# A change to a kernel

A Trainium2 kernel in raw Bass for eight cores. Each change is traced through the code before it is run; then its result is given, and at the end why.

## The inputs

From the reference program:

~~~python
D_MODEL = 1024
BATCH = 8
SEQ = 2048
DEPTH = 2
MIX_WIDTH = D_MODEL // 2
RET_HEADS = 4
RET_V_DIM = MIX_WIDTH // RET_HEADS
RET_QK_DIM = RET_V_DIM // 2
RET_CHUNK = 128
SC_WIDTH = MIX_WIDTH
SC_KERNEL = 3
CF_WIDTH = MIX_WIDTH
CF_KERNEL = 31
N_BRANCH = 3
D_FF = int(round(8 * D_MODEL / 3 / 256)) * 256
FFN_KERNEL = 3
ROPE_BASE = 10000.0
EPS = 1e-6
IN_SIZES = [RET_HEADS * RET_QK_DIM, RET_HEADS * RET_QK_DIM, MIX_WIDTH, MIX_WIDTH,
            SC_WIDTH, SC_WIDTH, SC_WIDTH, CF_WIDTH, CF_WIDTH, N_BRANCH * D_MODEL]
IN_WIDTH = sum(IN_SIZES)
def setup_inputs(seed: int = 0) -> dict:
    key = jax.random.key(seed)
    ks = jax.random.split(key, 20)
    f32 = jnp.float32
    def w(k, shape, fan_in):
        return jax.random.normal(k, shape, f32) * (fan_in ** -0.5)
    def gain(k, shape):
        return 1.0 + 0.02 * jax.random.normal(k, shape, f32)
    def small(k, shape):
        return 0.01 * jax.random.normal(k, shape, f32)
    L = DEPTH
    return {
        "x": jax.random.normal(ks[0], (BATCH, SEQ, D_MODEL), f32),
        "norm_mix_pre": gain(ks[1], (L, D_MODEL)),
        "norm_mix_post": gain(ks[2], (L, D_MODEL)),
        "norm_ffn_pre": gain(ks[3], (L, D_MODEL)),
        "norm_ffn_post": gain(ks[4], (L, D_MODEL)),
        "w_in": w(ks[5], (L, D_MODEL, IN_WIDTH), D_MODEL),
        "w_ret_out": w(ks[6], (L, MIX_WIDTH, D_MODEL), MIX_WIDTH),
        "sc_conv_w": w(ks[7], (L, SC_KERNEL, SC_WIDTH), SC_KERNEL),
        "w_sc_out": w(ks[8], (L, SC_WIDTH, D_MODEL), SC_WIDTH),
        "cf_conv_w": w(ks[9], (L, CF_KERNEL, CF_WIDTH), CF_KERNEL),
        "cf_conv_b": small(ks[10], (L, CF_WIDTH)),
        "cf_ln_g": gain(ks[11], (L, CF_WIDTH)),
        "cf_ln_b": small(ks[12], (L, CF_WIDTH)),
        "w_cf_out": w(ks[13], (L, CF_WIDTH, D_MODEL), CF_WIDTH),
        "w_o": w(ks[14], (L, D_MODEL, D_MODEL), D_MODEL),
        "w_up": w(ks[15], (L, D_MODEL, 2 * D_FF), D_MODEL),
        "ffn_conv_w": w(ks[16], (L, FFN_KERNEL, 2 * D_FF), FFN_KERNEL),
        "w_down": w(ks[17], (L, D_FF, D_MODEL), D_FF),
    }
~~~

## The kernel

This version passes the check below. Parts that the changes do not touch are left out, as marked.

~~~python
import numpy as np
import concourse.bass as bass
import concourse.mybir as mybir
from concourse.bass_utils import run_bass_kernel_spmd
F32 = mybir.dt.float32
BF16 = mybir.dt.bfloat16
AF = mybir.ActivationFunctionType
ALU = mybir.AluOpType
D = 1024
SEQ = 2048
NL = 2
NFF = 22
# ... lines 13 to 15 left out
PV_MIXPRE, PV_FFNPRE, PV_SCW, PV_CFW, PV_CFB, PV_LNG, PV_LNB, PV_FGW, PV_FVW = 0, 8, 16, 28, 156, 160, 164, 168, 234
NPV = 300
# ... lines 18 to 22 left out
def weight_blocks():
    blocks = [("q", 8, 512), ("k", 8, 512), ("v", 8, 512), ("g", 8, 512)]
    blocks += [("cf%d" % j, 8, 256) for j in range(4)]
# ... lines 26 to 36 left out
def prep_layer_stream(inp, l):
# ... lines 38 to 46 left out
    for j in range(4):
        s = slice(j * 128, (j + 1) * 128)
        parts["sc%d" % j] = np.concatenate([w_in[:, 1536:2048][:, s], w_in[:, 2048:2560][:, s], w_in[:, 2560:3072][:, s]], axis=1)
        parts["cf%d" % j] = np.concatenate([w_in[:, 3072:3584][:, s], w_in[:, 3584:4096][:, s]], axis=1)
# ... lines 51 to 53 left out
    for f in range(8):
        s = slice(f * 128, (f + 1) * 128)
# ... lines 56 to 62 left out
    for j in range(NFF):
        s = slice(j * 128, (j + 1) * 128)
# ... lines 65 to 74 left out
def prep_pv(inp, l):
# ... lines 76 to 85 left out
    pv[:, PV_CFB:PV_CFB + 4] = fm(inp["cf_conv_b"][l], 4)
# ... lines 87 to 116 left out
class Sem:
    def __init__(self, nc, name):
# ... lines 119 to 121 left out
        self.at = {}
    def inc(self, key, by=1):
        self.n += by
        self.at[key] = self.n
        return by
    def note(self, key):
        self.at[key] = self.n
    def count(self, key):
        return self.at.get(key, 0)
class Sketch:
    def wait_ge(self, *a):
        return self
    def then_inc(self, *a):
        return self
# ... lines 136 to 139 left out
class Eng:
# ... lines 141 to 143 left out
    def wait_ge(self, sem, key):
        v = sem.count(key)
        if self.past.get(sem.name, 0) < v:
            self.past[sem.name] = v
            self.e.wait_ge(sem.h, v)
class Banks:
    def __init__(self, first):
        self.first = first
        self.at = {}
# ... lines 153 to 168 stand in the diff
    x_d = nc.dram_tensor("x", [SEQ, D], F32, kind="ExternalInput").ap()
    wst_d = nc.dram_tensor("wst", [NL, 128, WCOLS], F32, kind="ExternalInput").ap()
    pv_d = nc.dram_tensor("pv", [128, NL, NPV], F32, kind="ExternalInput").ap()
    gbc_d = nc.dram_tensor("gbc", [NL, 4, 128, D], F32, kind="ExternalInput").ap()
    cst_d = nc.dram_tensor("cst", [128, NCST], F32, kind="ExternalInput").ap()
# ... lines 174 to 179 left out
    PV = nc.alloc_sbuf_tensor("PVt", [128, NL, NPV], F32)
# ... lines 181 to 183 left out
    ONEC = nc.alloc_sbuf_tensor("ONEC", [128, 128], BF16)
# ... lines 185 to 194 left out
    PS = nc.alloc_psum_tensor("PS", [128, 8, 512], F32)
    ARENA = nc.alloc_sbuf_tensor("arena", [128, 105 * 512], BF16)
    def place(kb, shape, dtype):
        n = int(np.prod(shape))
        o = int(kb * 512)
        a = ARENA[:, o:o + n * (2 if dtype == F32 else 1)]
        if dtype == F32:
            a = a.bitcast(F32)
        if len(shape) == 1:
            return a
        if len(shape) == 2:
            return a.rearrange("p (a b) -> p a b", a=shape[0])
        return a.rearrange("p (a b c) -> p a b c", a=shape[0], b=shape[1])
    ART, AST, ACFT = place(0, [4, 1024], BF16), place(8, [4, 1024], BF16), place(16, [4, 1024], BF16)
    QT, KT, QXT = place(24, [2, 1024], BF16), place(28, [2, 1024], BF16), place(32, [2, 1024], BF16)
    ROPE = [place(66, [2, 512], F32), place(36, [2, 512], F32)]
    T1, T2 = [place(40 + 2 * i, [512], F32) for i in range(2)], [place(44 + 2 * i, [512], F32) for i in range(2)]
    CX, SB = [place(48 + 2 * i, [512], F32) for i in range(2)], [place(48 + 2 * i, [512], F32) for i in range(2)]
    VB, SG = [place(52 + i, [512], BF16) for i in range(2)], [place(54 + i, [512], BF16) for i in range(2)]
    KZ, SMK = [place(56 + i, [256], BF16) for i in range(2)], [place(58 + i, [512], BF16) for i in range(2)]
# ... lines 215 to 221 stand in the diff
    MT = place(24, [8, 1024], BF16)
    SGM = [place(40 + 2 * i, [512], F32) for i in range(3)]
    MM_, TM = [place(46 + 2 * i, [512], F32) for i in range(2)], [place(50 + 2 * i, [512], F32) for i in range(2)]
    WD, ACTT = place(0, [NFF, 1024], BF16), place(44, [NFF, 1024], BF16)
    ACC = [[place(88 + 8 * i + 4 * gv, [1024], F32) for gv in range(2)] for i in range(2)]
    PN = {"f": [place(76 + 4 * i, [1024], F32) for i in range(2)], "m": [place(88 + 4 * i, [1024], F32) for i in range(2)]}
    HN = {"f": [place(84 + 2 * i, [1024], BF16) for i in range(2)], "m": [place(96 + 2 * i, [1024], BF16) for i in range(2)]}
    SQ = {"f": [place(72 + 2 * i, [1024], BF16) for i in range(2)], "m": [place(100 + 2 * i, [1024], BF16) for i in range(2)]}
# ... lines 230 to 237 left out
    for i, (s, name) in enumerate(stream):
        size = 2 * offs[name][1] * offs[name][2]
        if top + size > RING_B:
            top = 0
        lies.append((top, top + size))
        over.append(max([j for j in range(i) if lies[j][0] < top + size and lies[j][1] > top], default=-1))
        top += size
# ... lines 245 to 249 left out
    with nc.cleanup_on_exit():
        cst_in, pv_in, wd_in = Sem(nc, "cst_in"), Sem(nc, "pv_in"), Sem(nc, "wd_in")
        gpost_in, gpre_in = Sem(nc, "gpost_in"), Sem(nc, "gpre_in")
        x_in = [Sem(nc, "x_in%d" % i) for i in range(8)]
# ... lines 254 to 256 left out
        sh_in = [Sem(nc, "sh_in%d" % i) for i in range(4)]
        pre_mm, qk_mm, ret_mm, sc_mm = Sem(nc, "pre_mm"), Sem(nc, "qk_mm"), Sem(nc, "ret_mm"), Sem(nc, "sc_mm")
        cf_mm, ln_mm, mrg_mm, y_mm, up_mm = Sem(nc, "cf_mm"), Sem(nc, "ln_mm"), Sem(nc, "mrg_mm"), Sem(nc, "y_mm"), Sem(nc, "up_mm")
        pre_act, ret_act, sc_act, cf_act = Sem(nc, "pre_act"), Sem(nc, "ret_act"), Sem(nc, "sc_act"), Sem(nc, "cf_act")
# ... lines 261 to 263 left out
        cf_dve, ln_dve, mrg_dve, post_dve = Sem(nc, "cf_dve"), Sem(nc, "ln_dve"), Sem(nc, "mrg_dve"), Sem(nc, "post_dve")
        up_dve = Sem(nc, "up_dve")
        pre_pool, post_pool, ret_pool, up_pool = Sem(nc, "pre_pool"), Sem(nc, "post_pool"), Sem(nc, "ret_pool"), Sem(nc, "up_pool")
        sems = [cst_in, pv_in, wd_in, gpost_in, gpre_in, *x_in, *rope_in, *ring_in, *out_sent, *sh_in,
                pre_mm, qk_mm, ret_mm, sc_mm, cf_mm, ln_mm, mrg_mm, y_mm, up_mm,
                pre_act, ret_act, sc_act, cf_act, ln_act, mrg_act, post_act, up_act,
                cst_dve, pre_dve, qk_dve, ret_dve, sc_dve, cf_dve, ln_dve, mrg_dve, post_dve, up_dve,
                pre_pool, post_pool, ret_pool, up_pool, ln_pool]
        banks = Banks((cst_in, "none"))
        def bank(key):
            return PS[:, banks.at[key], :]
        def pair(key):
            b = banks.at[key]
            return PS[:, b:b + 2, :].rearrange("p a b -> p (a b)")
        def bank_b(key):
            return PS[:, banks.at[key], :].bitcast(BF16)[:, 0:512]
        def bank_w(key):
            return PS[:, banks.at[key], :].bitcast(BF16)
        HS = [0, 2, 1, 3]
        def tensor_prog(pe):
# ... lines 284 to 288 left out
            def transposes(s, sub, t, spare=None):
                k = (s, sub, t)
                if spare is None:
                    b, free = banks.take(("tr",) + k, pre_act, k + ("ht",))
                    pe.wait_ge(*free)
                else:
                    banks.at[("tr",) + k] = spare
# ... lines 296 to 303 left out
            def qk(s):
                for pt in range(2):
                    for which in ("q", "k"):
# ... lines 307 to 309 left out
                        for c in range(2):
                            for half in range(2):
                                key = (s, which, pt, c, half)
                                b, free = banks.take(("qk",) + key, qk_dve, key)
                                pe.wait_ge(*free)
                                for kc in range(8):
                                    t = pe.e.matmul(PS[:, b, :], lhsT=W[:, kc, half * 256 + c * 128:half * 256 + (c + 1) * 128],
# ... lines 317 to 322 left out
            def ret_front(s, i):
                l, hf = s % 2, s // 2
                n = hf * 8 + i
                tok = slice(i * 128, (i + 1) * 128)
# ... lines 327 to 330 left out
                b, free = banks.take(("v",) + k, ret_act, k + ("v",))
                pe.wait_ge(*free)
                for kc in range(8):
                    t = pe.e.matmul(PS[:, b, :], lhsT=HT[:, kc, tok], rhs=Wv[:, kc, :], start=kc == 0, stop=kc == 7)
                t.then_inc(ret_mm.h, ret_mm.inc(k + ("v",)))
                block_ready(s, "g")
                b, free = banks.take(("g",) + k, ret_act, k + ("g",))
                pe.wait_ge(*free)
                for kc in range(8):
                    t = pe.e.matmul(PS[:, b, :], lhsT=HT[:, kc, tok], rhs=Wg[:, kc, :], start=kc == 0, stop=kc == 7)
                t.then_inc(ret_mm.h, ret_mm.inc(k + ("g",)))
                b, free = banks.take(("kt",) + k, ret_dve, k + ("kz",))
                pe.wait_ge(*free)
# ... lines 344 to 347 left out
                for ab in range(2):
                    b, free = banks.take(("s%d" % ab,) + k, ret_dve, k + ("sm%d" % ab,))
                    pe.wait_ge(*free)
                for h in range(4):
                    o = HS[h]
                    rows = slice((h % 2) * 64, (h % 2) * 64 + 64)
                    t = pe.e.matmul(bank(("s%d" % (o // 2),) + k)[:, (o % 2) * 128:(o % 2) * 128 + 128],
                                    lhsT=KT[rows, h // 2, tok], rhs=QT[rows, h // 2, tok], start=True, stop=True)
                t.then_inc(ret_mm.h, ret_mm.inc(k + ("s",)))
            def ret_out(s, i):
                l, hf = s % 2, s // 2
                n = hf * 8 + i
# ... lines 360 to 366 stand in the diff
                if n > 0:
                    pe.wait_ge(ret_dve, before(s, i) + ("rb",))
                    pe.wait_ge(qk_dve, (s, "qx", i // 4))
                for h in range(4):
                    o = HS[h]
                    rows = slice((h % 2) * 64, (h % 2) * 64 + 64)
                    out = bank(("o%d" % (o // 2),) + k)[:, (o % 2) * 128:(o % 2) * 128 + 128]
                    t = pe.e.matmul(out, lhsT=SMK[i % 2][:, o * 128:(o + 1) * 128], rhs=VB[i % 2][:, h * 128:(h + 1) * 128],
                                    start=True, stop=n == 0)
                    if n > 0:
                        t = pe.e.matmul(out, lhsT=QXT[rows, h // 2, tok], rhs=RB[rows, l, h // 2, :], start=False, stop=True)
                t.then_inc(ret_mm.h, ret_mm.inc(k + ("o",)))
                if n < 15:
                    b, free = banks.take(("kv",) + k, ret_dve, k + ("rs",))
                    pe.wait_ge(*free)
                    pe.wait_ge(ret_dve, k + ("kz",))
                    for p in range(2):
                        t = pe.e.matmul(PS[:, b, p * 256:(p + 1) * 256], lhsT=KZ[i % 2][:, p * 128:(p + 1) * 128],
                                        rhs=VB[i % 2][:, p * 256:(p + 1) * 256], start=True, stop=True)
                    t.then_inc(ret_mm.h, ret_mm.inc(k + ("kv",)))
            def ret_tail(s, i):
                k = (s, i)
                b, free = banks.take(("at",) + k, ret_act, k + ("art",))
                pe.wait_ge(*free)
                pe.wait_ge(ret_dve, k + ("aa",))
                for k4 in range(4):
                    t = pe.e.transpose(out=bank_b(("at",) + k)[:, k4 * 128:(k4 + 1) * 128],
# ... lines 394 to 409 stand in the diff
                for pt in range(2):
                    for c in range(3):
                        key = (s, j, pt, c)
                        b, free = banks.take(("sc",) + key, sc_dve if c == 2 else sc_act, key)
                        pe.wait_ge(*free)
                        for kc in range(8):
                            t = pe.e.matmul(PS[:, b, :], lhsT=W[:, kc, c * 128:(c + 1) * 128],
# ... lines 417 to 419 left out
            def sc_tail(s, j):
                for pt in range(2):
                    key = (s, j, pt, "u")
                    b, free = banks.take(("sc",) + key, sc_dve, key)
                    pe.wait_ge(*free)
                    pe.wait_ge(sc_dve, (s, j, 1, 2))
                    for t3 in range(3):
                        t = pe.e.matmul(PS[:, b, :], lhsT=DGS[j % 2][:, t3, :], rhs=PJ[j % 2][:, pt * 512 + t3:pt * 512 + t3 + 512],
# ... lines 428 to 436 left out
            def cf_front(s, j, pt):
                W = ring(s, "cf%d" % j)
                block_ready(s, "cf%d" % j)
                for c in range(2):
                    key = (s, j, pt, c)
                    b, free = banks.take(("cf",) + key, cf_dve, (s, j, pt))
                    if c == 1:
                        banks.freed[b] = (cf_act, key)
                    pe.wait_ge(*free)
                    for kc in range(8):
                        t = pe.e.matmul(PS[:, b, :], lhsT=W[:, kc, c * 128:(c + 1) * 128],
                                        rhs=HT[:, kc, pt * 512:(pt + 1) * 512], start=kc == 0, stop=kc == 7)
# ... lines 449 to 467 stand in the diff
                    b, free = banks.take(("ln",) + key, ln_act if what == "m" else ln_dve, (s, "msq") if what == "m" else (s, "var"), 2)
                    for f in free:
                        pe.wait_ge(*f)
# ... lines 471 to 477 stand in the diff
                for f in range(8):
                    W = ring(s, "gb%d" % f)
                    Wg = W[:, 0, 0:3072].rearrange("p (k n) -> p k n", n=384)
                    Wb = W[:, 0, 3072:4608].rearrange("p (k n) -> p k n", n=384)
                    block_ready(s, "gb%d" % f)
                    for pt in range(2):
                        sl = slice(pt * 512, (pt + 1) * 512)
                        for br in range(3):
                            key = (s, f, pt, br)
                            b, free = banks.take(("mg",) + key, mrg_act, key)
                            pe.wait_ge(*free)
                            for kc in range(8):
                                t = pe.e.matmul(PS[:, b, :], lhsT=Wg[:, kc, br * 128:(br + 1) * 128], rhs=HT[:, kc, sl],
                                                start=kc == 0, stop=kc == 7)
                            t.then_inc(mrg_mm.h, mrg_mm.inc(key + ("g",)))
                            b, free = banks.take(("my",) + key, mrg_dve, key)
                            pe.wait_ge(*free)
                            if br == 0:
                                pe.wait_ge(ret_act, (s, 7, "art"))
# ... lines 497 to 500 left out
                            for k4 in range(4):
                                t = pe.e.matmul(PS[:, b, :], lhsT=Wb[:, k4, br * 128:(br + 1) * 128], rhs=AB[br][:, k4, sl],
# ... lines 503 to 505 left out
            def wo(s):
                for t in range(8):
                    k = (s, "f", t)
                    pe.wait_ge(mrg_dve, (s, 7, t // 4, 2, "mt"))
                    b, free = banks.take(("y",) + k, post_dve, k + ("t",), 2)
                    for f in free:
                        pe.wait_ge(*f)
                    for h in range(2):
                        Wo = ring(s, "wo%d" % h)
                        block_ready(s, "wo%d" % h)
                        for kc in range(8):
                            y = pe.e.matmul(PS[:, b + h, :], lhsT=MT[:, kc, t * 128:(t + 1) * 128], rhs=Wo[:, kc, :],
# ... lines 518 to 523 left out
            def up(s):
                def take(j):
                    at = []
                    for gv in range(2):
                        b, free = banks.take(("up", s, j, gv), up_dve, (s, j, gv), 2)
                        for f in free:
                            pe.wait_ge(*f)
                        at.append(b)
                    return at
                def half(at, j, gv, pt):
                    W = ring(s, "up%d" % j)
                    for kc in range(8):
                        u = pe.e.matmul(PS[:, at[gv] + pt, :], lhsT=W[:, kc, gv * 128:(gv + 1) * 128],
# ... lines 537 to 541 left out
                at = [take(0), take(1)]
                spare = [at[1][0] + 1, at[1][1] + 1, at[1][0] + 1]
# ... lines 544 to 546 left out
                half(at[0], 0, 0, 0)
                half(at[0], 0, 1, 0)
                transposes(s, "f", late[0], spare[0])
                block_ready(s, "up1")
                half(at[1], 1, 0, 0)
                transposes(s, "f", late[1], spare[1])
                half(at[1], 1, 1, 0)
# ... lines 554 to 556 left out
                for j in range(2):
                    for gv in range(2):
                        half(at[j], j, gv, 1)
                for j in range(2, NFF):
                    block_ready(s, "up%d" % j)
                    at = take(j)
                    for gv in range(2):
                        for pt in range(2):
                            half(at, j, gv, pt)
            def down(s):
                for t in range(8):
                    k = (s + 1, "m", t)
                    b, free = banks.take(("y",) + k, post_dve, k + ("t",), 2)
                    for f in free:
# ... lines 571 to 573 left out
                    for h in range(2):
                        for kc in range(NFF):
                            y = pe.e.matmul(PS[:, b + h, :], lhsT=ACTT[:, kc, t * 128:(t + 1) * 128], rhs=WD[:, kc, h * 512:(h + 1) * 512],
# ... lines 577 to 579 left out
                        transposes(s + 1, "m", t - LAG["f"])
                y_mm.note(("down", s))
            pe.wait_ge(cst_dve, "idb")
            for t in range(8 - LAG["f"]):
                transposes(0, "m", t)
# ... lines 585 to 591 stand in the diff
                wo(s)
                up(s)
                down(s)
        def scalar_prog(act):
            def square_y(k):
# ... lines 597 to 599 left out
                act.e.activation(out=SQ[k[1]][t % 2], in_=pair(("y",) + k), func=AF.Square, scale=1.0 / 32.0,
                                 accum_out=NRM[:, 0, t:t + 1]).then_inc(post_act.h, post_act.inc(k))
            def square_x(k):
                s, sub, t = k
                if s in (0, 2) and sub == "m":
                    act.wait_ge(x_in[t], s)
# ... lines 606 to 608 left out
                act.e.activation(out=HN[sub][t % 2], in_=X[:, t, :], func=AF.Square, scale=1.0 / 32.0,
# ... lines 610 to 627 left out
            def ret_front(s, i):
# ... lines 629 to 631 left out
                act.e.activation(out=VB[i % 2], in_=bank(("v",) + k), func=AF.Copy).then_inc(ret_act.h, ret_act.inc(k + ("v",)))
                act.wait_ge(ret_mm, k + ("g",))
                act.wait_ge(ret_dve, (s, i - 2, "aa"))
                act.e.activation(out=SG[i % 2], in_=bank(("g",) + k), func=AF.Silu).then_inc(ret_act.h, ret_act.inc(k + ("g",)))
            def ret_norm(s, i):
                k = (s, i)
                act.wait_ge(ret_dve, k + ("nmr",))
                for h in range(4):
                    o = HS[h]
                    a = act.e.activation(out=ON[i % 2][:, h * 128:(h + 1) * 128],
                                         in_=bank(("o%d" % (o // 2),) + k)[:, (o % 2) * 128:(o % 2) * 128 + 128],
                                         func=AF.Identity, scale=SM[:, 4 + h:5 + h], bias=SM[:, 12 + h:13 + h])
                a.then_inc(ret_act.h, ret_act.inc(k + ("on",)))
            def ret_tail(s, i):
                k = (s, i)
                act.wait_ge(ret_mm, k + ("at",))
                act.e.activation(out=ART[:, :, i * 128:(i + 1) * 128], in_=bank_b(("at",) + k).rearrange("p (k n) -> p k n", n=128),
                                 func=AF.Copy).then_inc(ret_act.h, ret_act.inc(k + ("art",)))
            def sc_front(s, j):
                for pt in range(2):
# ... lines 652 to 654 left out
                    act.e.activation(out=BJ[j % 2][:, pt * 512:(pt + 1) * 512], in_=bank(("sc",) + key + (0,)), func=AF.Copy
# ... lines 656 to 658 left out
                    act.e.activation(out=CX[pt], in_=bank(("sc",) + key + (1,)), func=AF.Copy
                                     ).then_inc(sc_act.h, sc_act.inc(key + (1,)))
            def cf_front(s, j, pt):
                key = (s, j, pt, 1)
                act.wait_ge(cf_mm, key)
# ... lines 664 to 681 stand in the diff
                act.e.activation(out=RSTD, in_=pair(("ln", s, "m")), func=AF.Square).then_inc(ln_act.h, ln_act.inc((s, "msq")))
            def ln_root(s):
                act.wait_ge(ln_dve, (s, "var"))
                act.e.activation(out=RSTD, in_=RSTD, func=AF.Ln).then_inc(ln_act.h, ln_act.inc((s, "log")))
                act.wait_ge(ln_act, (s, "log"))
                act.e.activation(out=RSTD, in_=RSTD, func=AF.Exp, scale=-0.5).then_inc(ln_act.h, ln_act.inc((s, "rstd")))
            def ln_silu(s, j):
                l = s % 2
                act.wait_ge(ln_pool, (s, j))
                act.e.activation(out=ACFT[:, j, :], in_=LNT[j % 2], func=AF.Silu, scale=PV[:, l, PV_LNG + j:PV_LNG + j + 1],
                                 bias=PV[:, l, PV_LNB + j:PV_LNB + j + 1]).then_inc(ln_act.h, ln_act.inc((s, "c", j)))
            def merge(s):
                for f in range(8):
                    for pt in range(2):
                        for br in range(3):
# ... lines 697 to 699 left out
                            act.e.activation(out=SGM[br], in_=bank(("mg",) + key), func=AF.Tanh, scale=0.5).then_inc(mrg_act.h, mrg_act.inc(key))
            def up(s):
                l, hf = s % 2, s // 2
                for j in range(NFF):
                    for gv, col in ((0, PV_FGW), (1, PV_FVW)):
# ... lines 705 to 708 left out
                        a = act.e.activation(out=ACC[j % 2][gv], in_=pair(("up",) + key), func=AF.Copy, scale=PV[:, l, c:c + 1])
# ... lines 710 to 713 left out
                    act.e.activation(out=ACC[j % 2][0], in_=ACC[j % 2][0], func=AF.Silu).then_inc(up_act.h, up_act.inc((s, j, "s")))
            for t in range(8):
                square_x((0, "m", t))
                if t >= 1:
                    evict((0, "m", t - 1))
# ... lines 719 to 733 stand in the diff
                for j in range(4):
                    if j < 3:
                        sc_front(s, j + 1)
                    ln_silu(s, j)
                merge(s)
# ... lines 739 to 741 left out
        def vector_prog(dve):
# ... lines 743 to 769 left out
            def qk(s):
                for pt in range(2):
                    dve.wait_ge(rope_in[pt], s)
                    rp = ROPE[pt]
                    for which in ("q", "k"):
                        dst = QT if which == "q" else KT
                        for c in range(2):
                            key = (s, which, pt, c)
                            dve.wait_ge(qk_mm, key + (0,))
                            dve.e.tensor_tensor(out=T1[c], in0=bank(("qk",) + key + (0,)), in1=rp[:, 0, :], op=ALU.mult
                                                ).then_inc(qk_dve.h, qk_dve.inc(key + (0,)))
                            dve.wait_ge(qk_mm, key + (1,))
                            dve.e.tensor_tensor(out=T2[c], in0=bank(("qk",) + key + (1,)), in1=rp[:, 1, :], op=ALU.mult
# ... lines 783 to 786 left out
                            if which == "q":
                                dve.wait_ge(qk_dve, (s, "rope", which, pt, c))
                                for r4 in range(4):
                                    cs = slice(pt * 512 + r4 * 128, pt * 512 + (r4 + 1) * 128)
# ... lines 791 to 793 left out
            def ret_front(s, i):
# ... lines 795 to 803 left out
                for ab in range(2):
                    dve.e.tensor_tensor(out=SMK[i % 2][:, ab * 256:(ab + 1) * 256], in0=bank(("s%d" % ab,) + k)[:, 0:256],
                                        in1=dmask[:, ab * 256:(ab + 1) * 256], op=ALU.mult
                                        ).then_inc(ret_dve.h, ret_dve.inc(k + ("sm%d" % ab,)))
            def ret_state(s, i):
# ... lines 809 to 811 left out
                if n < 15:
# ... lines 813 to 817 left out
                    for p in range(2):
                        for jj in range(2):
                            rows = slice(jj * 64, (jj + 1) * 64)
                            t = dve.e.scalar_tensor_tensor(
                                out=RS[rows, l, p, :], in0=RS[rows, l, p, :], scalar=CST[rows, C_GC + p:C_GC + p + 1],
                                in1=bank(("kv",) + k)[rows, p * 256 + jj * 128:p * 256 + (jj + 1) * 128], op0=ALU.mult, op1=ALU.add)
# ... lines 824 to 828 left out
                dve.wait_ge(ret_act, (s, i - 1, "on"))
                for h in range(4):
                    o = HS[h]
                    t = dve.e.bn_stats(out=SM[:, 40 + h * 6:46 + h * 6],
                                       in_=bank(("o%d" % (o // 2),) + k)[:, (o % 2) * 128:(o % 2) * 128 + 128])
# ... lines 834 to 838 left out
            def ret_norm(s, i):
# ... lines 840 to 845 left out
                dve.wait_ge(ret_act, k + ("on",))
                dve.wait_ge(ret_act, k + ("g",))
                dve.wait_ge(ret_mm, (s, i - 2, "at"))
                dve.e.tensor_tensor(out=AA[i % 2], in0=ON[i % 2], in1=SG[i % 2], op=ALU.mult).then_inc(ret_dve.h, ret_dve.inc(k + ("aa",)))
            def sc_front(s, j):
# ... lines 851 to 858 left out
                for t3 in range(3):
                    c = PV_SCW + j * 3 + t3
                    dve.e.tensor_scalar(out=DGS[j % 2][:, t3, :], in0=ident_f, scalar1=PV[:, l, c:c + 1], scalar2=None, op0=ALU.mult)
                for pt in range(2):
# ... lines 863 to 865 left out
                    dve.e.tensor_tensor(out=P[:, 2 + pt * 512:2 + (pt + 1) * 512], in0=bank(("sc",) + key + (2,)), in1=CX[pt], op=ALU.mult
# ... lines 867 to 869 left out
            def sc_tail(s, j):
                for pt in range(2):
# ... lines 872 to 874 left out
                    dve.e.tensor_tensor(out=AST[:, j, pt * 512:(pt + 1) * 512], in0=bank(("sc",) + key + ("u",)),
                                        in1=BJ[j % 2][:, pt * 512:(pt + 1) * 512], op=ALU.mult
                                        ).then_inc(sc_dve.h, sc_dve.inc(key + ("u",)))
            def cf_taps(s):
                l = s % 2
                dve.wait_ge(cf_mm, (s - 1, 3, 1, "u"))
                dve.wait_ge(qk_dve, (s, "rope", "k", 1, 1))
                for j in range(4):
                    w = PV[:, l, PV_CFW + j * 32:PV_CFW + (j + 1) * 32]
                    t = dve.e.tensor_tensor(out=WT[:, j], in0=CST[:, C_DL:C_DL + 32].unsqueeze(1).to_broadcast([128, 32, 32]),
                                            in1=w.unsqueeze(2).to_broadcast([128, 32, 32]), op=ALU.mult)
                t.then_inc(cf_dve.h, cf_dve.inc((s, "wt")))
            def cf_front(s, j, pt):
                l, hf = s % 2, s // 2
                if pt == 0:
                    dve.e.memset(G[:, j, 1054:1056], 0.0)
                    if hf == 0:
                        dve.e.memset(G[:, j, 0:30], 0.0)
                    else:
                        dve.e.tensor_copy(out=G[:, j, 0:30], in_=GH[:, l, j, :])
                key = (s, j, pt)
                dve.wait_ge(cf_mm, key + (0,))
                dve.wait_ge(cf_act, key + (1,))
                dve.e.scalar_tensor_tensor(out=G[:, j, 30 + pt * 512:30 + (pt + 1) * 512], in0=SB[pt], scalar=1.0, in1=bank(("cf",) + key + (0,)),
                                           op0=ALU.add, op1=ALU.mult).then_inc(cf_dve.h, cf_dve.inc(key))
                if pt == 1:
                    dve.wait_ge(cf_dve, (s, j, 1))
                    dve.e.tensor_copy(out=GH[:, l, j, :], in_=G[:, j, 1024:1054]).then_inc(cf_dve.h, cf_dve.inc((s, j, "gh")))
            def ln_var(s):
                dve.wait_ge(ln_mm, (s, "e2"))
                dve.wait_ge(ln_act, (s, "msq"))
                dve.e.scalar_tensor_tensor(out=RSTD, in0=pair(("ln", s, "e2")), scalar=EPS, in1=RSTD, op0=ALU.add, op1=ALU.subtract
                                           ).then_inc(ln_dve.h, ln_dve.inc((s, "var")))
            def ln_center(s, j):
# ... lines 909 to 915 stand in the diff
                        m = MM_[pt]
                        for br in range(3):
                            key = (s, f, pt, br)
                            dve.wait_ge(mrg_mm, key + ("y",))
                            dve.wait_ge(mrg_act, key)
                            out = m if br == 0 else TM[br - 1]
                            dve.e.scalar_tensor_tensor(out=out, in0=SGM[br], scalar=1.0, in1=bank(("my",) + key), op0=ALU.add, op1=ALU.mult
# ... lines 923 to 930 left out
            def halos(s):
                l = s % 2
                w = PV[:, l, PV_FGW:PV_FGW + 6 * NFF].rearrange("p (g j t) -> p g j t", g=2, t=3)
# ... lines 934 to 943 left out
            def up(s):
# ... lines 945 to 948 left out
                for j in range(NFF):
                    for gv, col in ((0, PV_FGW), (1, PV_FVW)):
# ... lines 951 to 954 left out
                        dve.e.scalar_tensor_tensor(out=acc[:, 1:1024], in0=u[:, 0:1023], scalar=PV[:, l, c + 1:c + 2], in1=acc[:, 1:1024],
                                                   op0=ALU.mult, op1=ALU.add).then_inc(up_dve.h, up_dve.inc(key + (1,)))
                        dve.wait_ge(up_dve, key + (1,))
                        v = dve.e.scalar_tensor_tensor(out=acc[:, 2:1024], in0=u[:, 0:1022], scalar=PV[:, l, c:c + 1], in1=acc[:, 2:1024],
# ... lines 959 to 970 left out
            dve.e.memset(ONEC[:], 1.0 / 512.0).then_inc(cst_dve.h, cst_dve.inc("idb"))
            for t in range(8):
                pre((0, "m", t))
            dve.wait_ge(pv_in, "pv")
            for s in range(NS):
                if s >= 2:
# ... lines 977 to 987 stand in the diff
                sc_front(s, 0)
                for j in range(4):
                    if j < 3:
                        sc_front(s, j + 1)
                    ln_center(s, j)
# ... lines 993 to 997 left out
        def pool_prog(pool):
            loaded = [0]
            def used(i):
# ... lines 1001 to 1007 left out
                if name.startswith("cf"):
                    return cf_mm, ("block", i)
# ... lines 1010 to 1014 left out
            def load(i):
                s, name = stream[i]
                o, kc, n = offs[name]
                lo, hi = lies[i]
                if over[i] >= 0:
                    pool.wait_ge(*used(over[i]))
                if i >= 8:
                    pool.wait_ge(*used(i - 8))
                pool.e.dma_start(out=RING[:, lo // 2:hi // 2].rearrange("p (a b) -> p a b", b=512),
                                 in_=wst_d[s % 2, :, o:o + kc * n].rearrange("p (a b) -> p a b", b=512)
                                 ).then_inc(ring_in[i % 8].h, ring_in[i % 8].inc(i, 16))
            def load_after(done):
                while loaded[0] < len(stream) and max(over[loaded[0]], loaded[0] - 8) <= done:
                    load(loaded[0])
                    loaded[0] += 1
            def root(dst, src, n, sem, key, eps=EPS):
                pool.e.tensor_scalar(out=dst, in0=src, scalar1=eps, scalar2=None, op0=ALU.add).then_inc(sem.h, sem.inc(key + ("eps",)))
                pool.wait_ge(sem, key + ("eps",))
                pool.e.tensor_tensor(out=dst, in0=dst, in1=HALF[:, 0:n], op=ALU.pow).then_inc(sem.h, sem.inc(key))
# ... lines 1034 to 1041 left out
            def boundary(s, sub):
                for t in range(8):
                    root_y((s, sub, t))
                    if s < NS and t >= 1:
                        root_x((s, sub, t - 1))
                if s < NS:
# ... lines 1048 to 1053 stand in the diff
            for s in range(NS):
                load_after(block_no[(s, "q")])
                load_after(block_no[(s, "k")])
                for i in range(8):
                    pool.wait_ge(ret_dve, (s, i, "mv"))
# ... lines 1059 to 1061 left out
                for j in range(4):
                    load_after(block_no[(s, "sc%d" % j)])
                    pool.wait_ge(ln_dve, (s, "d", j))
                    pool.wait_ge(ln_act, (s, "rstd"))
                    pool.e.tensor_tensor(out=LNT[j % 2], in0=LNT[j % 2], in1=RSTD, op=ALU.mult).then_inc(ln_pool.h, ln_pool.inc((s, j)))
# ... lines 1067 to 1086 left out
        def sync_prog(sp):
            def x_load(s, t):
                n = s // 2 * 8 + t
                sp.e.dma_start(out=X[:, t, :], in_=x_d[n * 128:(n + 1) * 128, :]).then_inc(x_in[t].h, x_in[t].inc(s, 16))
            def gains(s, sub):
                if sub == "f":
                    sp.e.dma_start(out=GPOST[:], in_=gbc_d[s % 2, 1]).then_inc(gpost_in.h, gpost_in.inc((s, sub), 16))
                    sp.e.dma_start(out=GPRE[:], in_=gbc_d[s % 2, 2]).then_inc(gpre_in.h, gpre_in.inc((s, sub), 16))
                    return
                if s > 0:
                    sp.e.dma_start(out=GPOST[:], in_=gbc_d[(s - 1) % 2, 3]).then_inc(gpost_in.h, gpost_in.inc((s, sub), 16))
                if s < NS:
                    sp.e.dma_start(out=GPRE[:], in_=gbc_d[s % 2, 0]).then_inc(gpre_in.h, gpre_in.inc((s, sub), 16))
            def rope(s, pt):
                c = s // 2 * 1024 + pt * 512
# ... lines 1102 to 1109 stand in the diff
            rope(0, 1)
            sp.e.dma_start(out=PV[:], in_=pv_d).then_inc(pv_in.h, pv_in.inc("pv", 16))
            for s in range(NS):
                sp.wait_ge(pre_dve, (s, "m", 7, "hn"))
                gains(s, "f")
                for j in range(4):
                    sp.wait_ge(cf_dve, (s, j, "gh"))
                    for d in range(4):
                        for c in range(4):
                            sp.e.dma_start(out=SH[j][d * 32:(d + 1) * 32, c, :], in_=G[c * 32:(c + 1) * 32, j, d:d + 1052]
                                           ).then_inc(sh_in[j].h, sh_in[j].inc(s, 16))
                sp.wait_ge(pre_dve, (s, "f", 7, "hn"))
                gains(s + 1, "m")
# ... lines 1123 to 1141 left out
        banks.reset()
# ... lines 1143 to 1174 left out
~~~

## The check

Each version is built for the chip and then run in the instruction-level simulator with its race detector on. The run must end, and the outputs must be finite and agree with the reference within bounds. A version can fail by a data race, a semaphore race, a deadlock, NaN or inf, wrong values, a read of memory that it has not written, or a refusal by the build. The simulator fills memory that was never written with NaN and refuses most reads of bytes that still belong to an earlier tile.

## Change 1, to the kernel above

~~~diff
--- before.py
+++ after.py
@@ -153,16 +153,18 @@
         self.reset()
     def reset(self):
         self.g = 0
+        self.size = 8
         self.freed = [self.first] * 8
-    def take(self, key, sem, freed_key, n=1):
-        if n == 2:
-            self.g += self.g % 2
-        b = self.g % 8
-        self.g += n
-        free = self.freed[b:b + n]
-        self.freed[b:b + n] = [(sem, freed_key)] * n
-        self.at[key] = b
-        return b, (free[0] if n == 1 else free)
+    def take(self, key, sem, freed_key, n=1, at=None):
+        if at is None:
+            if n == 2:
+                self.g += self.g % 2
+            at = self.g % self.size
+            self.g += n
+        free = self.freed[at:at + n]
+        self.freed[at:at + n] = [(sem, freed_key)] * n
+        self.at[key] = at
+        return at, (free[0] if n == 1 else free)
 def build():
     nc = bass.Bass("TRN2", target_bir_lowering=False, dynamic_dma_scratch_size=16384)
     blocks, offs, WCOLS = weight_blocks()
@@ -215,7 +217,8 @@
     ON, AA = [place(60 + 2 * i, [512], F32) for i in range(2)], [place(64 + i, [512], BF16) for i in range(2)]
     PJ, BJ = [place(66 + 3 * i, [1026], BF16) for i in range(2)], [place(72 + 2 * i, [1024], BF16) for i in range(2)]
     DGS = [place(76 + i, [3, 128], BF16) for i in range(2)]
-    G, CB, CSQ = place(78, [4, 1056], BF16), place(24, [4, 1024], BF16), place(32, [4, 1024], BF16)
+    G, CB = place(78, [4, 1056], BF16), [place(24 + 2 * j, [1024], BF16) for j in range(4)]
+    CSQ = [place(kb, [1024], BF16) for kb in (36, 38, 32, 34)]
     SH = [place(kb, [4, 1052], BF16) for kb in (88, 96.25, 66, 8)]
     WT = place(40, [4, 32, 32], BF16)
     MU, RSTD, LNT = place(88, [1024], F32), place(92, [1024], F32), [place(96 + 4 * i, [1024], F32) for i in range(2)]
@@ -360,7 +363,7 @@
                 tok = slice(i * 128, (i + 1) * 128)
                 k = (s, i)
                 for ab in range(2):
-                    b, free = banks.take(("o%d" % ab,) + k, ret_act, k + ("on",))
+                    b, free = banks.take(("o%d" % ab,) + k, ret_act, k + ("on",), at=6 + ab)
                     pe.wait_ge(*free)
                 pe.wait_ge(ret_act, k + ("v",))
                 pe.wait_ge(ret_dve, k + ("sm1",))
@@ -394,16 +397,24 @@
                                        in_=AA[i % 2][:, k4 * 128:(k4 + 1) * 128], identity=IDB[:])
                 t.then_inc(ret_mm.h, ret_mm.inc(k + ("at",)))
             def ret(s):
+                banks.size = 6
+                cf_front(s, 0, 0)
                 for i in range(8):
                     ret_front(s, i)
-                    if i == 7:
+                    if i < 7:
+                        cf_front(s, (i + 1) // 2, (i + 1) % 2)
+                    else:
                         for name in ("v", "g"):
                             ret_mm.note(("block", block_no[(s, name)]))
+                        cf_conv(s, 0)
+                    ret_out(s, i)
                     if i >= 1:
                         ret_tail(s, i - 1)
-                    cf_front(s, i // 2, i % 2)
-                    ret_out(s, i)
+                cf_conv(s, 1)
+                cf_conv(s, 2)
                 ret_tail(s, 7)
+                cf_conv(s, 3)
+                banks.size = 8
             def sc_front(s, j):
                 W = ring(s, "sc%d" % j)
                 block_ready(s, "sc%d" % j)
@@ -449,19 +460,18 @@
                     t.then_inc(cf_mm.h, cf_mm.inc(key))
                 if pt == 1:
                     cf_mm.note(("block", block_no[(s, "cf%d" % j)]))
-            def cf(s):
-                for j in range(4):
-                    for pt in range(2):
-                        key = (s, j, pt, "u")
-                        b, free = banks.take(("cf",) + key, cf_act, (s, j, pt, "csq"))
-                        pe.wait_ge(*free)
-                        pe.wait_ge(sh_in[j], s)
-                        pe.wait_ge(cf_dve, (s, "wt"))
-                        for p in range(8):
-                            for c in range(4):
-                                t = pe.e.matmul(PS[c * 32:(c + 1) * 32, b, :], lhsT=WT[:, j, c * 8 + p, :],
-                                                rhs=SH[j][:, c, pt * 512 + 4 * p:pt * 512 + 4 * p + 512], start=p == 0, stop=p == 7)
-                        t.then_inc(cf_mm.h, cf_mm.inc(key))
+            def cf_conv(s, j):
+                for pt in range(2):
+                    key = (s, j, pt, "u")
+                    b, free = banks.take(("cf",) + key, cf_act, (s, j, pt, "csq"))
+                    pe.wait_ge(*free)
+                    pe.wait_ge(sh_in[j], s)
+                    pe.wait_ge(cf_dve, (s, "wt"))
+                    for p in range(8):
+                        for c in range(4):
+                            t = pe.e.matmul(PS[c * 32:(c + 1) * 32, b, :], lhsT=WT[:, j, c * 8 + p, :],
+                                            rhs=SH[j][:, c, pt * 512 + 4 * p:pt * 512 + 4 * p + 512], start=p == 0, stop=p == 7)
+                    t.then_inc(cf_mm.h, cf_mm.inc(key))
             def ln(s):
                 for what, src in (("m", CB), ("e2", CSQ)):
                     key = (s, what)
@@ -471,7 +481,7 @@
                     for pt in range(2):
                         pe.wait_ge(cf_act, (s, 3, pt, "csq"))
                         for j in range(4):
-                            t = pe.e.matmul(PS[:, b + pt, :], lhsT=ONEC[:], rhs=src[:, j, pt * 512:(pt + 1) * 512], start=j == 0, stop=j == 3)
+                            t = pe.e.matmul(PS[:, b + pt, :], lhsT=ONEC[:], rhs=src[j][:, pt * 512:(pt + 1) * 512], start=j == 0, stop=j == 3)
                     t.then_inc(ln_mm.h, ln_mm.inc(key))
             def merge(s):
                 AB = [ART, AST, ACFT]
@@ -585,7 +595,6 @@
             for s in range(NS):
                 qk(s)
                 ret(s)
-                cf(s)
                 ln(s)
                 sc(s)
                 merge(s)
@@ -664,18 +673,17 @@
                 if j > 0:
                     act.wait_ge(cf_dve, (s, j - 1, pt))
                 act.e.activation(out=SB[pt], in_=bank(("cf",) + key), func=AF.Tanh, scale=0.5).then_inc(cf_act.h, cf_act.inc(key))
-            def cf(s):
+            def cf_conv(s, j):
                 l = s % 2
-                for j in range(4):
-                    bias = PV[:, l, PV_CFB + j:PV_CFB + j + 1]
-                    for pt in range(2):
-                        key = (s, j, pt)
-                        sl = slice(pt * 512, (pt + 1) * 512)
-                        act.wait_ge(cf_mm, key + ("u",))
-                        act.e.activation(out=CB[:, j, sl], in_=bank(("cf",) + key + ("u",)), func=AF.Identity, bias=bias
-                                         ).then_inc(cf_act.h, cf_act.inc(key + ("cb",)))
-                        act.e.activation(out=CSQ[:, j, sl], in_=bank(("cf",) + key + ("u",)), func=AF.Square, bias=bias
-                                         ).then_inc(cf_act.h, cf_act.inc(key + ("csq",)))
+                bias = PV[:, l, PV_CFB + j:PV_CFB + j + 1]
+                for pt in range(2):
+                    key = (s, j, pt)
+                    sl = slice(pt * 512, (pt + 1) * 512)
+                    act.wait_ge(cf_mm, key + ("u",))
+                    act.e.activation(out=CB[j][:, sl], in_=bank(("cf",) + key + ("u",)), func=AF.Identity, bias=bias
+                                     ).then_inc(cf_act.h, cf_act.inc(key + ("cb",)))
+                    act.e.activation(out=CSQ[j][:, sl], in_=bank(("cf",) + key + ("u",)), func=AF.Square, bias=bias
+                                     ).then_inc(cf_act.h, cf_act.inc(key + ("csq",)))
             def ln_mean(s):
                 act.wait_ge(ln_mm, (s, "m"))
                 act.e.activation(out=MU, in_=pair(("ln", s, "m")), func=AF.Copy).then_inc(ln_act.h, ln_act.inc((s, "mu")))
@@ -719,15 +727,22 @@
             evict((0, "m", 7))
             act.wait_ge(pv_in, "pv")
             for s in range(NS):
+                cf_front(s, 0, 0)
                 for i in range(8):
                     ret_front(s, i)
                     if i >= 1:
                         ret_norm(s, i - 1)
+                    if i < 7:
+                        cf_front(s, (i + 1) // 2, (i + 1) % 2)
+                    else:
+                        cf_conv(s, 0)
+                    if i >= 1:
                         ret_tail(s, i - 1)
-                    cf_front(s, i // 2, i % 2)
+                cf_conv(s, 1)
                 ret_norm(s, 7)
+                cf_conv(s, 2)
                 ret_tail(s, 7)
-                cf(s)
+                cf_conv(s, 3)
                 ln_mean(s)
                 sc_front(s, 0)
                 ln_root(s)
@@ -909,7 +924,7 @@
                 dve.wait_ge(ln_act, (s, "mu"))
                 if j >= 2:
                     dve.wait_ge(ln_act, (s, "c", j - 2))
-                dve.e.tensor_tensor(out=LNT[j % 2], in0=CB[:, j, :], in1=MU, op=ALU.subtract).then_inc(ln_dve.h, ln_dve.inc((s, "d", j)))
+                dve.e.tensor_tensor(out=LNT[j % 2], in0=CB[j], in1=MU, op=ALU.subtract).then_inc(ln_dve.h, ln_dve.inc((s, "d", j)))
             def merge(s):
                 for f in range(8):
                     for pt in range(2):
@@ -977,11 +992,13 @@
                     ret_dve.at[("state", s)] = ret_dve.count((s - 2, 7, "rb"))
                 qk(s)
                 cf_taps(s)
+                cf_front(s, 0, 0)
                 for i in range(8):
                     ret_front(s, i)
                     if i >= 1:
                         ret_norm(s, i - 1)
-                    cf_front(s, i // 2, i % 2)
+                    if i < 7:
+                        cf_front(s, (i + 1) // 2, (i + 1) % 2)
                     ret_state(s, i)
                 ret_norm(s, 7)
                 ln_var(s)
@@ -1048,6 +1065,11 @@
                     root_x((s, sub, 7))
             pool.e.memset(HALF[:], -0.5).then_inc(ret_pool.h, ret_pool.inc("half"))
             pool.wait_ge(ret_pool, "half")
+            for b in range(4):
+                if b > 0:
+                    pool.wait_ge(x_in[3 if b == 1 else 7], 0)
+                load(b)
+                loaded[0] += 1
             load_after(-1)
             for t in range(8):
                 root_x((0, "m", t))
@@ -1102,8 +1124,8 @@
                 sp.e.dma_start(out=ROPE[pt], in_=rope_d[:, :, c:c + 512].rearrange("t p n -> p t n")
                                ).then_inc(rope_in[pt].h, rope_in[pt].inc(s, 16))
             x_load(0, 0)
+            gains(0, "m")
             sp.e.dma_start(out=CST[:], in_=cst_d).then_inc(cst_in.h, cst_in.inc("cst", 16))
-            gains(0, "m")
             for t in range(1, 8):
                 x_load(0, t)
             rope(0, 0)
~~~

### Trace

1. Hunks in order.
 - `Banks`: adds `size` and `at=`; touches PSUM bank choice.
 - CB and CSQ become lists: CB at 24, 26, 28, 30 KB; CSQ at 36, 38, 32, 34 KB.
 - `ret_out`: o0 and o1 pinned to banks 6 and 7.
 - PE `ret`: size 6, `cf_front` one slot earlier, `ret_out` before `ret_tail(i-1)`, convolutions woven into the end.
 - PE `cf` becomes `cf_conv(s, j)`; `ln` indexes `src[j]`; the call `cf(s)` goes.
 - ACT: the same split and a new order.
 - DVE: `CB[j]` in `ln_center`; `cf_front` earlier.
 - Pool: blocks 0 to 3 loaded by hand, with waits on `x_in[3]` and `x_in[7]`.
 - SP: `gains(0, "m")` before CST.

2. `Banks`. `take(..., at=6)` returns `freed[6:7][0]` and leaves `g` alone. Pair takes occur only where size is 8, and `g` is made even, so a pair starts at 6 at most. While size is 6 the takes are single and land in 0 to 5. `freed` is kept per bank, so moving from modulo 8 to modulo 6 and back keeps each bank's last reader. `reset` sets 8 again for the second pass.

3. First takes in `ret(s)`. `qk` makes 16 takes with a `qk_dve` key, the last eight in a row, so all eight banks end with a `qk_dve` key, 6 and 7 included. Then the order is c0' c1' (0,0), v0 g0 kt0 s0 s1, c0 c1 (0,1), kv0. Six back: s1 waits on c0' (`cf_dve`), c0 on c1' (`cf_act`), c1 on v0, kv0 on g0. DVE and ACT both run `cf_front(s, 0, 0)` first, so these waits can be met. At i=1: v on kt0, g on s0, kt on s1, s0 on c0, s1 on c1, c0 on kv0 (`rs`), c1 on v1, kv on g1, at0 on kt1. `rs` comes from `ret_state(0)`, whose PE inputs are already issued.

4. Middle trip, nine takes: v g kt s0 s1 c0 c1 kv at. Six back: v waits on the previous s0, g on s1, kt on c0, s0 on c1, s1 on kv, c0 on at, c1 on this v, kv on this g, at on this kt. Can a consumer be stuck behind later PE work? c0 needs `art` of the chunk whose tail PE has already issued. ACT reaches that `ret_tail` after `ret_norm` and `cf_front`, whose matmuls precede it on PE. kv needs Silu(g), which waits for `(s, i - 2, "aa")`; DVE made that in the previous trip. No cycle.

5. Moving `ret_out(i)` before `ret_tail(i-1)`. `ret_out(i)` takes banks 6 and 7 after `on(i-1)`. ACT does `ret_norm(i-1)` after `ret_front(i)`, before `cf_front` number i+1. It needs `nmr(i-1)`, produced by DVE after its `ret_front(i)` with Pool's help, from `ret_out(i-1)`. None of that needs the tail. The tail then needs `aa(i-1)`, which needs `on(i-1)` and `at(i-3)`, both earlier. DVE's bn_stats read of banks 6 and 7 precedes `nmr` and so `on`, so releasing them by `on` covers both readers. The hidden waits guarding VB, SMK and KZ are not printed; the order of `o` and `kv` between chunks is unchanged.

6. Last trip, i=7: v g kt s0 s1, conv0 u0 u1, kv, at6, conv1, conv2, at7, conv3. Six back: conv0 waits on at5 and v7; kv on g7; at6 on kt7; conv1 on s0 and s1; conv2 on conv0's two `csq`; at7 on kv; conv3 on at6 and conv1 u0. With n=15 kv drops out: at6 on g7, conv1 on kt7 and s0, conv2 on s1 and conv0 u0, at7 on conv0 u1, conv3 on at6 and conv1 u0. ACT order is norm6, conv0, tail6, conv1, norm7, conv2, tail7, conv3. PE's `ret_tail(7)` needs `aa(7)`, hence norm7, which follows only conv1 on ACT; PE issued conv1 before. No cycle.

7. Does conv0 overwrite live data? CB[0] is 24–26 KB, in QT (24–28). QT and KT are last read by PE in `ret_front(7)`, ahead of conv0 in PE order. The Trainium skill's tensor engine page states that matmuls start and complete in program order, and ACT waits on `cf_mm` for "u". DVE's QT reads for QXT precede `wt`, on which conv0 waits; PE also waited for `(s, "qx", 1)` from i=4. CB[1] lies in QT, CB[2] and CB[3] in KT: all dead.

8. CSQ. QXT is 32–36 KB and read by `ret_out(7)`, which runs after conv0. Had CSQ[0] stayed at 32 this would race. It is at 36–38, CSQ[1] at 38–40, both in ROPE[1], whose DVE reads end in `qk`. CSQ[2] and CSQ[3] lie in QXT, written only after PE's conv2 and conv3, which follow `ret_out(7)`. Closed by that order. MT still covers 24–40, exactly the same bytes as before.

9. SH and G. Conv j waits on `sh_in[j]`, sent after `gh`. SH[2] at 66–74.2 clears AA (64–66); SH[3] at 8–16.2 clears ART (0–8), and AST and ACFT are written after the convolutions. The earlier G write at 78 follows `qk` on DVE, whose `qk_mm` waits lie behind `down(s-1)`, the last reader of ACTT. WT (40–48) and SB (48–52) do not overlap. SB for j=0 waits on `cf_mm` of this s; later j wait on `cf_dve (s, j - 1, pt)`.

10. `cf_taps` waits for `(s - 1, 3, 1, "u")`, still the last convolution. `ln` waits for `(s, 3, pt, "csq")`; ACT writes CB and CSQ for j=0 to 3 in order, so that count covers the rest. `src[j][:, ...]` and `CB[j]` are 128 by 512 and 128 by 1024, as before.

11. Weight blocks. Is cf3 available at i=5? The old order needed cf3 at i=6, before v was released at i=7, so its load cannot depend on v or g. cf0 was already needed before `ret_out(0)`, ahead of Pool's first `mv` wait. The lines after that wait are left out; the printed loads follow "q" and "k".

12. Pool's start. `load(b)` would block for ever if `over[b]` were 0 or more, since PE's q needs Pool's `root_x`. The old code held v, g and cf0 to cf3 without cf3 covering v, 8+8+16 = 32 KB of a ring filled in order, so the ring is at least 32 KB and q, k, v, g (32 KB) have `over` -1. SP's x loads wait on nothing printed, so 16 on `x_in[3]` and `x_in[7]` arrives. `loaded[0]` becomes 4 and `load_after(-1)` goes on from there. Key 0 counts 16; the reload for s=2 comes far later.

13. PE neighbours. `ret_front` ends with row tiles into s0 and s1; the next matmuls use other banks. Convolution outputs use column quadrants of one bank with the full row span, as before. The row-tile collision the Trainium skill's PSUM page warns of needs a shared bank, and none is newly shared.

14. Forecast: no fault found. The riskiest new access is ACT's conv writes into QT, KT and QXT while the last chunk is open; it closes on `act.wait_ge(cf_mm, key + ("u",))` with conv2 issued after `ret_out(s, 7)`. What remains uncertain is the left-out waits.

Verdict before the run: it passes the check (chance of passing: 88 in 100).

### Result

The version passed the check. It also gave the right result on a Trainium2 chip.

## Why change 1 passed

A near version deadlocked:

~~~text
DeadlockException: Deadlock detected!
simulate(): machine quiescent with 5 timeline(s) still parked — deadlock:
  Core 0: DVE waits for PE, PE waits for ACT, ACT waits for DVE.
  Core 0: DVE is stuck at I-15779 (EventSemaphore, just before kernel.py:816): ret_mm (Sem137) is 16 and must be >= 17. PE I-498 (Matmult, kernel.py:355) would add 1, but comes 4 instructions after I-494, where PE is stuck; 205 more instructions would add to it.
[cut]
~~~

From that version to this one:

~~~diff
--- before.py
+++ after.py
@@ -154,14 +154,16 @@
     def reset(self):
         self.g = 0
+        self.size = 8
         self.freed = [self.first] * 8
-    def take(self, key, sem, freed_key, n=1):
-        if n == 2:
-            self.g += self.g % 2
-        b = self.g % 8
-        self.g += n
-        free = self.freed[b:b + n]
-        self.freed[b:b + n] = [(sem, freed_key)] * n
-        self.at[key] = b
-        return b, (free[0] if n == 1 else free)
+    def take(self, key, sem, freed_key, n=1, at=None):
+        if at is None:
+            if n == 2:
+                self.g += self.g % 2
+            at = self.g % self.size
+            self.g += n
+        free = self.freed[at:at + n]
+        self.freed[at:at + n] = [(sem, freed_key)] * n
+        self.at[key] = at
+        return at, (free[0] if n == 1 else free)
 def build():
     nc = bass.Bass("TRN2", target_bir_lowering=False, dynamic_dma_scratch_size=16384)
@@ -362,5 +364,5 @@
                 k = (s, i)
                 for ab in range(2):
-                    b, free = banks.take(("o%d" % ab,) + k, ret_act, k + ("on",))
+                    b, free = banks.take(("o%d" % ab,) + k, ret_act, k + ("on",), at=6 + ab)
                     pe.wait_ge(*free)
                 pe.wait_ge(ret_act, k + ("v",))
@@ -396,4 +398,5 @@
                 t.then_inc(ret_mm.h, ret_mm.inc(k + ("at",)))
             def ret(s):
+                banks.size = 6
                 cf_front(s, 0, 0)
                 for i in range(8):
@@ -412,4 +415,5 @@
                 ret_tail(s, 7)
                 cf_conv(s, 3)
+                banks.size = 8
             def sc_front(s, j):
                 W = ring(s, "sc%d" % j)
~~~

The easiest place to break was the bank that the next chunk's scores take. `ret_norm` trails by one chunk: ACT's "on" of chunk i-1 needs DVE's "nmr", which DVE makes after its `ret_front(s, i)`, and that needs the score matmuls of chunk i. So no PE wait ahead of those matmuls may ask for "on" of chunk i-1. That rule follows from the printed order of the calls, taking "nmr" to be made in DVE's `ret_norm`, whose first lines are left out.

The near version rotates over eight banks, and moving `ret_tail` behind `ret_out` puts "at" after "kv". From o0 of a full trip to the scores of the next, the takes are then o0, o1, kv, at, v, g, kt, s0, s1, so s1 lands eight takes after o0 and waits on the previous "on". Trip 0 has no "at", so chunk 2 is first caught.

The message fits: chunks 0 and 1 give 6 and 7 increments, then v, g and kt make 16, counting one for kt in left-out lines. DVE wants 17, the scores. PE I-498 is four past the wait, likely the fourth score matmul. PE waits for ACT, ACT for DVE, DVE for PE.

`at=6 + ab` with `banks.size = 6` makes `ret_out` the only bank take inside `ret` that asks for "on". The earlier kernel was protected by its order: with `ret_tail` first, "at" and cf's c0 took those banks, after the scores.

The trace in hindsight. The forecast was right. Steps 3 to 6 decided it: their six-back waits recount correctly, and step 5 has "on" of chunk i-1 depending on DVE's `ret_front(i)`, the very link that closes the near version's cycle; step 2 had put o0 and o1 outside the rotation. Step 14 named the SBUF reuse of QT, KT and QXT as riskiest; the near run shows the bank order was the tighter place. Step 5 left the guards of VB, SMK and KZ to unprinted lines, step 11 the later block loads, and step 14 the remaining waits; the pass settles these for this build, and the chip run gave the right result.

To carry over. When matmul stages sharing a rotating set of PSUM banks are reordered, recount which earlier take each new one lands on, and check that its release does not need a result of the matmul about to be issued.
